# Dilated attention: q and k projections of units 1 to 3 moved from the seven-product pair to direct chunks, with input tiles and pools rearranged to suit

A Trainium2 kernel in Tile, reviewed for correctness before it was run.

## The reference

~~~python
import jax, jax.numpy as jnp
from jax import lax
import numpy as np
D_MODEL = 1024
BATCH = 1
SEQ = 512
DEPTH = 2
N_MIXERS = 2
N_A_LAYERS = (DEPTH + 1) // 2
N_B_LAYERS = DEPTH // 2
RMS_EPS = 1e-6
NEG_INF = -1e30
A_GROUPS = ((128, 1), (512, 4), (2048, 16))
A_N_GROUPS = len(A_GROUPS)
A_HEADS = 16
A_HEAD_DIM = D_MODEL // A_HEADS
A_WIDTH = A_HEADS * A_HEAD_DIM
A_IN_WIDTH = A_N_GROUPS * 3 * A_WIDTH
ROPE_THETA = 10000.0
B_HEADS = 4
B_KEY_DIM = D_MODEL // 2 // B_HEADS
B_VAL_DIM = D_MODEL // B_HEADS
B_QK_WIDTH = B_HEADS * B_KEY_DIM
B_V_WIDTH = B_HEADS * B_VAL_DIM
B_GATE_RANK = 16
B_GATE_TAU = 16.0
B_CHUNK = 64
B_IN_WIDTH = 2 * B_QK_WIDTH + 2 * B_V_WIDTH + 2 * B_GATE_RANK
FFN_HIDDEN = -(-8 * D_MODEL // (3 * 256)) * 256
kernel_name = "hybrid_dilated_attn_gla_encoder"
def rms_norm(x, gain):
    xf = x.astype(jnp.float32)
    y = xf * lax.rsqrt(jnp.mean(xf * xf, axis=-1, keepdims=True) + RMS_EPS)
    return (y * gain.astype(jnp.float32)).astype(x.dtype)
def rope(x, positions):
    half = x.shape[-1] // 2
    inv_freq = ROPE_THETA ** (-jnp.arange(half, dtype=jnp.float32) / half)
    ang = positions.astype(jnp.float32)[:, None] * inv_freq[None, :]
    cos = jnp.cos(ang)[:, None, :]
    sin = jnp.sin(ang)[:, None, :]
    xf = x.astype(jnp.float32)
    x1, x2 = xf[..., :half], xf[..., half:]
    return jnp.concatenate([x1 * cos - x2 * sin, x2 * cos + x1 * sin], axis=-1).astype(x.dtype)
def dilated_window_attention(q, k, v, window, dilation):
    bsz, seq, nh, dh = q.shape
    half = window // (2 * dilation)
    L = seq // dilation
    nb = -(-L // half)
    Lp = nb * half
    def to_phase(t):
        t = t.reshape(bsz, L, dilation, nh, dh)
        return jnp.moveaxis(t, 2, 1).reshape(bsz * dilation, L, nh, dh)
    n = bsz * dilation
    qp = jnp.pad(to_phase(q), ((0, 0), (0, Lp - L), (0, 0), (0, 0))).reshape(n, nb, half, nh, dh)
    def key_blocks(t):
        t = jnp.pad(to_phase(t), ((0, 0), (half, Lp - L + half), (0, 0), (0, 0)))
        t = t.reshape(n, nb + 2, half, nh, dh)
        return jnp.concatenate([t[:, :-2], t[:, 1:-1], t[:, 2:]], axis=2)
    kb = key_blocks(k)
    vb = key_blocks(v)
    tq = jnp.arange(nb)[:, None] * half + jnp.arange(half)[None, :]
    tk = jnp.arange(nb)[:, None] * half + jnp.arange(3 * half)[None, :] - half
    dist = tk[:, None, :] - tq[:, :, None]
    valid = (tk[:, None, :] >= 0) & (tk[:, None, :] < L) & (jnp.abs(dist) <= half)
    scores = jnp.einsum("nbqhd,nbkhd->nbhqk", qp.astype(jnp.float32), kb.astype(jnp.float32)) * (dh ** -0.5)
    scores = jnp.where(valid[None, :, None], scores, NEG_INF)
    m = jnp.max(scores, axis=-1, keepdims=True)
    p = jnp.exp(scores - m)
    l = jnp.sum(p, axis=-1)
    o = jnp.einsum("nbhqk,nbkhd->nbqhd", p, vb.astype(jnp.float32))
    o = o / jnp.moveaxis(l, 2, 3)[..., None]
    lse = jnp.moveaxis(m[..., 0] + jnp.log(l), 2, 3)
    def from_phase(t):
        rest = t.shape[4:]
        t = t.reshape(bsz, dilation, Lp, nh, *rest)[:, :, :L]
        return jnp.moveaxis(t, 1, 2).reshape(bsz, seq, nh, *rest)
    return from_phase(o), from_phase(lse)
def dilated_attention_mixer(h, w_in, q_gain, k_gain, w_out, positions):
    bsz, seq, _ = h.shape
    qkv = (h @ w_in).reshape(bsz, seq, A_N_GROUPS, 3, A_HEADS, A_HEAD_DIM)
    outs, lses = [], []
    for g, (window, dilation) in enumerate(A_GROUPS):
        q = rope(rms_norm(qkv[:, :, g, 0], q_gain[g]), positions)
        k = rope(rms_norm(qkv[:, :, g, 1], k_gain[g]), positions)
        v = qkv[:, :, g, 2]
        o, lse = dilated_window_attention(q, k, v, window, dilation)
        outs.append(o)
        lses.append(lse)
    alpha = jax.nn.softmax(jnp.stack(lses, axis=0), axis=0)
    out = jnp.sum(alpha[..., None] * jnp.stack(outs, axis=0), axis=0)
    return out.reshape(bsz, seq, A_WIDTH).astype(h.dtype) @ w_out
def gla_chunk(q, k, v, log_a, strict):
    bsz, nh, seq, dk = q.shape
    dv = v.shape[-1]
    nc = seq // B_CHUNK
    q = q.astype(jnp.float32).reshape(bsz, nh, nc, B_CHUNK, dk)
    k = k.astype(jnp.float32).reshape(bsz, nh, nc, B_CHUNK, dk)
    v = v.astype(jnp.float32).reshape(bsz, nh, nc, B_CHUNK, dv)
    b = jnp.cumsum(log_a.astype(jnp.float32).reshape(bsz, nh, nc, B_CHUNK, dk), axis=3)
    b_last = b[..., -1:, :]
    q_t = q * jnp.exp(b)
    k_t = k * jnp.exp(-b)
    k_end = k * jnp.exp(b_last - b)
    mask = jnp.tril(jnp.ones((B_CHUNK, B_CHUNK), dtype=bool), k=-1 if strict else 0)
    attn = jnp.where(mask, jnp.einsum("bhncd,bhnsd->bhncs", q_t, k_t), 0.0)
    o_intra = jnp.einsum("bhncs,bhnse->bhnce", attn, v)
    chunk_kv = jnp.einsum("bhncd,bhnce->bhnde", k_end, v)
    decay = jnp.exp(b_last[..., 0, :])
    def step(state, inp):
        kv_n, dec_n = inp
        return dec_n[..., None] * state + kv_n, state
    init = jnp.zeros((bsz, nh, dk, dv), jnp.float32)
    _, s_in = lax.scan(step, init, (jnp.moveaxis(chunk_kv, 2, 0), jnp.moveaxis(decay, 2, 0)))
    s_in = jnp.moveaxis(s_in, 0, 2)
    o_inter = jnp.einsum("bhncd,bhnde->bhnce", q_t, s_in)
    return (o_intra + o_inter).reshape(bsz, nh, seq, dv)
def _heads(t, nh):
    bsz, seq, _ = t.shape
    return t.reshape(bsz, seq, nh, -1).transpose(0, 2, 1, 3)
def gla_mixer(h, w_in, w_gate_f, bias_gate_f, w_gate_b, bias_gate_b, out_gain, w_out):
    bsz, seq, _ = h.shape
    proj = h @ w_in
    cuts = np.cumsum([B_QK_WIDTH, B_QK_WIDTH, B_V_WIDTH, B_V_WIDTH, B_GATE_RANK]).tolist()
    q, k, v, r, zf, zb = jnp.split(proj, cuts, axis=-1)
    q = _heads(q, B_HEADS) * (B_KEY_DIM ** -0.5)
    k = _heads(k, B_HEADS)
    v = _heads(v, B_HEADS)
    log_af = jax.nn.log_sigmoid((zf @ w_gate_f + bias_gate_f).astype(jnp.float32)) / B_GATE_TAU
    log_ab = jax.nn.log_sigmoid((zb @ w_gate_b + bias_gate_b).astype(jnp.float32)) / B_GATE_TAU
    log_af = _heads(log_af, B_HEADS)
    log_ab = _heads(log_ab, B_HEADS)
    o_f = gla_chunk(q, k, v, log_af, strict=False)
    flip = lambda t: jnp.flip(t, axis=2)
    o_b = flip(gla_chunk(flip(q), flip(k), flip(v), flip(log_ab), strict=True))
    o = (o_f + o_b).transpose(0, 2, 1, 3)
    o = rms_norm(o, out_gain).reshape(bsz, seq, B_V_WIDTH)
    o = o * jax.nn.silu(r.astype(jnp.float32))
    return o.astype(h.dtype) @ w_out
def swiglu(h, w_gate_up, w_down):
    g, u = jnp.split(h @ w_gate_up, 2, axis=-1)
    return (jax.nn.silu(g) * u) @ w_down
def setup_inputs(seed: int = 0) -> dict:
    key = jax.random.key(seed)
    ks = jax.random.split(key, 16)
    def nrm(k, shape, scale):
        return jax.random.normal(k, shape, jnp.float32) * scale
    return {
        "x": nrm(ks[0], (BATCH, SEQ, D_MODEL), 1.0),
        "attn_norm": 1.0 + nrm(ks[1], (DEPTH, D_MODEL), 0.02),
        "ffn_norm": 1.0 + nrm(ks[2], (DEPTH, D_MODEL), 0.02),
        "a_w_in": nrm(ks[3], (N_A_LAYERS, D_MODEL, A_IN_WIDTH), D_MODEL ** -0.5),
        "a_q_norm": 1.0 + nrm(ks[4], (N_A_LAYERS, A_N_GROUPS, A_HEAD_DIM), 0.02),
        "a_k_norm": 1.0 + nrm(ks[5], (N_A_LAYERS, A_N_GROUPS, A_HEAD_DIM), 0.02),
        "a_w_out": nrm(ks[6], (N_A_LAYERS, A_WIDTH, D_MODEL), A_WIDTH ** -0.5),
        "b_w_in": nrm(ks[7], (N_B_LAYERS, D_MODEL, B_IN_WIDTH), D_MODEL ** -0.5),
        "b_w_gate_f": nrm(ks[8], (N_B_LAYERS, B_GATE_RANK, B_QK_WIDTH), B_GATE_RANK ** -0.5),
        "b_gate_bias_f": nrm(ks[9], (N_B_LAYERS, B_QK_WIDTH), 0.1),
        "b_w_gate_b": nrm(ks[10], (N_B_LAYERS, B_GATE_RANK, B_QK_WIDTH), B_GATE_RANK ** -0.5),
        "b_gate_bias_b": nrm(ks[11], (N_B_LAYERS, B_QK_WIDTH), 0.1),
        "b_out_norm": 1.0 + nrm(ks[12], (N_B_LAYERS, B_HEADS, B_VAL_DIM), 0.02),
        "b_w_out": nrm(ks[13], (N_B_LAYERS, B_V_WIDTH, D_MODEL), B_V_WIDTH ** -0.5),
        "ffn_w_gate_up": nrm(ks[14], (DEPTH, D_MODEL, 2 * FFN_HIDDEN), D_MODEL ** -0.5),
        "ffn_w_down": nrm(ks[15], (DEPTH, FFN_HIDDEN, D_MODEL), FFN_HIDDEN ** -0.5),
    }
def reference(x, attn_norm, ffn_norm, a_w_in, a_q_norm, a_k_norm, a_w_out, b_w_in, b_w_gate_f, b_gate_bias_f, b_w_gate_b, b_gate_bias_b, b_out_norm, b_w_out, ffn_w_gate_up, ffn_w_down):
    positions = jnp.arange(x.shape[1])
    h = x
    for i in range(DEPTH):
        j = i // N_MIXERS
        hn = rms_norm(h, attn_norm[i])
        if i % N_MIXERS == 0:
            mix = dilated_attention_mixer(hn, a_w_in[j], a_q_norm[j], a_k_norm[j], a_w_out[j], positions)
        else:
            mix = gla_mixer(hn, b_w_in[j], b_w_gate_f[j], b_gate_bias_f[j], b_w_gate_b[j], b_gate_bias_b[j], b_out_norm[j], b_w_out[j])
        h = h + mix.astype(h.dtype)
        h = h + swiglu(rms_norm(h, ffn_norm[i]), ffn_w_gate_up[i], ffn_w_down[i]).astype(h.dtype)
    return h
_drawn_inputs = setup_inputs
def setup_inputs(seed=0):
    import zlib
    import numpy as np
    out = dict(_drawn_inputs(seed))
    spreads = {}
    factors = {'a_q_norm': 8.0,
     'a_k_norm': 8.0,
     'b_gate_bias_f': 3.728,
     'b_gate_bias_b': 3.617,
     'b_out_norm': 5.823}
    for name, (base, spread) in spreads.items():
        noise = np.random.default_rng([zlib.crc32(name.encode()), seed]).standard_normal(out[name].shape)
        drawn = base * np.exp(spread * noise) if base else spread * noise
        out[name] = __import__('jax').numpy.asarray(drawn.astype(out[name].dtype))
    for name, factor in factors.items():
        out[name] = (out[name] * factor).astype(out[name].dtype)
    return out
~~~

## The kernel before

This version passed the check below.

Parts that the change does not touch are left out, as marked.

~~~python
import math
from contextlib import ExitStack, contextmanager
from functools import partial
import numpy as np
import concourse.bacc as _bacc
import concourse.bass as bass
import concourse.tile as tile
from concourse import mybir
from concourse.bass_utils import run_bass_kernel_spmd
from concourse.masks import make_identity
F32 = mybir.dt.float32
F32R = mybir.dt.float32r
AF = mybir.ActivationFunctionType
ALU = mybir.AluOpType
AX = mybir.AxisListType
PSUM = bass.MemoryType.PSUM
DRAM = bass.MemoryType.DRAM
P = 128
D = 1024
S = 512
KT = D // P
NT = S // P
HEADS = 16
HD = 64
HID = 2816
NH = HID // P
EPS = 1e-6
BIG = 1e30
B_HEADS = 4
DV = 256
TAU = 16.0
AHEAD = 100
OUT = 300
class Trunk:
    def __init__(self, ctx, tc, ins):
        self.tc = tc
        self.nc = tc.nc
        self.ins = ins
        base = ctx.enter_context(tc.tile_pool(name="base", bufs=1))
        self.pools = {tag: (base, n) for tag, n in self.BASE.items()}
        self.ps = ctx.enter_context(tc.tile_pool(name="ps", bufs=1, space=PSUM))
        self.dr = ctx.enter_context(tc.tile_pool(name="dr", bufs=1, space=DRAM))
        self.n = 0
    BASE = {"xs": 16, "h": 8, "wf": 2, "wh": 3, "wl": 3, "R": 1, "acc": 1, "sq": 1,
            "cols": 1, "ident": 1, "ones": 1, "eps": 1}
    LOCAL = {"ao": 4, "on": 2, "tab": 2}
    DILATED = {"zx": 4, "wA": 2, "wB": 2, "fa": 1}
    ATTN = {"qk": 16, "v": 8, "zs": 4, "wa": 4, "wb": 2, "sm": 3, "pt": 4, "ob": 2, "masks": 1, "mRc": 1, "ms": 1, "Rc": 1, "ebias": 1, "mst": 1,
            "qv": 2, "qr": 2, "qtmp": 1, "st": 2, "t2": 1, "stn": 2, "st0": 2, "mw": 2, "mL": 5}
    FFN = {"Rc": 4, "wB": 2, "a": NH - KT}
    MIX = {"wA": 4, "sh": 4, "sl": 4, "g": 7}
    GLA = {"qk": 8, "r": 8, "v": 8, "wg": 1, "z": 1, "rs": 2, "A": 2, "qs": 6, "kT": 6, "e": 4, "y": 1, "c": 1, "wa": 4,
           "state": 6, "later": 1, "reset": 1, "Rc": 1, "mid": 2, "full": 4}
    PBUFS = {"pp": 4, "s": 2, "t": 1, "o": 1}
    @contextmanager
    def phase(self, name, bufs):
        outer = self.pools
        with self.tc.tile_pool(name=name, bufs=1, reuse_waits="tile") as pool:
            self.pools = {**outer, **{tag: (pool, n) for tag, n in bufs.items()}}
            yield
        self.pools = outer
    def t(self, tag, shape=(P, S), dt=F32):
        self.n += 1
        pool, bufs = self.pools[tag]
        return pool.tile(list(shape), dt, tag=tag, name=f"{tag}_{self.n}", bufs=bufs)
    def p(self, tag, shape=(P, S)):
        self.n += 1
        return self.ps.tile(list(shape), F32, tag=tag, name=f"p{tag}_{self.n}",
                            bufs=self.PBUFS[tag])
    def consts(self):
        nc, t = self.nc, self.t
        self.cols = t("cols", (P, 48))
        nc.sync.dma_start(self.cols, self.ins["cols"])
        self.ident = t("ident", (P, P))
        make_identity(nc, self.ident)
        nc.scalar.preload_act_table_set("natural_log_exp_and_others")
        self.eps = t("eps", (P, 1))
        nc.vector.memset(self.eps, EPS)
        self.ones = t("ones", (P, P), F32R)
        nc.vector.memset(self.ones.bitcast(F32), 1.0)
    def split(self, src, shape, tag_h, tag_l):
        nc = self.nc
        hi = self.t(tag_h, shape, F32R)
        lo = self.t(tag_l, shape, F32R)
        nc.scalar.activation(hi, src, AF.Copy)
        self.low = nc.vector.tensor_sub(lo, src, hi.bitcast(F32))
        return hi, lo
    def weight(self, dram, cols, tag=None):
        with self.tc.high_priority(offset=AHEAD):
            wf = self.t("wf", (P, cols))
            self.nc.sync.dma_start(wf, dram)
            return self.split(wf, (P, cols), tag or "wh", tag or "wl")
    def mm3(self, out, wh, wl, xh, xl, start, stop):
        mm = self.nc.tensor.matmul
        mm(out, lhsT=wh, rhs=xh, start=start, stop=False)
        mm(out, lhsT=wh, rhs=xl, start=False, stop=False)
        self.multiplied = mm(out, lhsT=wl, rhs=xh, start=False, stop=stop)
    def rsqrt_small(self, out, v, tmp):
        nc = self.nc
        nc.scalar.activation(out, v, AF.Ln)
        nc.scalar.activation(out, out, AF.Exp, scale=-0.5)
        nc.vector.tensor_mul(tmp, out, out)
        nc.vector.tensor_mul(tmp, tmp, v)
        nc.vector.tensor_scalar(tmp, tmp, -0.5, 1.5, op0=ALU.mult, op1=ALU.add)
        nc.vector.tensor_mul(out, out, tmp)
    def rsqrt_wide(self, ss, count, tag):
        nc = self.nc
        r = self.t(tag)
        nc.scalar.activation(r, ss, AF.Ln, scale=1.0 / count, bias=self.eps)
        nc.scalar.activation(r, r, AF.Exp, scale=-0.5)
        v = self.t("e")
        nc.vector.tensor_scalar(v, ss, 1.0 / count, EPS, op0=ALU.mult, op1=ALU.add)
        y2 = self.t("e")
        nc.scalar.activation(y2, r, AF.Square)
        nc.vector.scalar_tensor_tensor(v, v, -0.5, y2, op0=ALU.mult, op1=ALU.mult)
        nc.vector.scalar_tensor_tensor(r, v, 1.5, r, op0=ALU.add, op1=ALU.mult)
        return r
    def gained(self, src, col, width=S):
        nc = self.nc
        xh = self.t("xs", (P, width), F32R)
        xl = self.t("xs", (P, width), F32R)
        nc.scalar.activation(xh, src, AF.Copy, scale=col)
        nc.vector.scalar_tensor_tensor(xl, src, col, xh.bitcast(F32),
                                       op0=ALU.mult, op1=ALU.subtract)
        return xh, xl
    def enter_norm(self, m, src, col):
        nc = self.nc
        self.x[m] = self.gained(src, col)
        self.add_square(m, src)
    def add_square(self, m, src, tag="sq"):
        nc = self.nc
        if m == 0:
            self.acc = self.t("acc")
            nc.scalar.activation(self.acc, src, AF.Square)
        else:
            sq = self.t(tag)
            nc.scalar.activation(sq, src, AF.Square)
            nc.vector.tensor_add(self.acc, self.acc, sq)
    def column_sums(self, ps, src):
        hi, lo = self.split(src, (P, S), "e", "e")
        self.nc.tensor.matmul(ps, lhsT=self.ones, rhs=hi, start=True, stop=False)
        self.nc.tensor.matmul(ps, lhsT=self.ones, rhs=lo, start=False, stop=True)
    def finish_norm(self):
        ss = self.p("s")
        self.column_sums(ss, self.acc)
        return self.rsqrt_wide(ss, D, "R")
    def load_h(self, dram, col0):
        self.h, self.x = [], [None] * KT
        for m in range(KT):
# ... lines 150 to 152 left out
            if col0 is not None:
                self.enter_norm(m, h, self.cols[:, col0 + m:col0 + m + 1])
    def enter_blocks(self, m):
        nc = self.nc
        src, col = self.h[m], self.cols[:, self.col0 + m:self.col0 + m + 1]
        if m < KT // 2:
            x = self.t("a", (P, 2, 256), F32R)
            xh, xl, part = x[:, 0], x[:, 1], src[:, 0:256]
        else:
            xh, xl, part = self.t("a", dt=F32R), self.t("a", dt=F32R), src
        nc.scalar.activation(xh, part, AF.Copy, scale=col)
        nc.vector.scalar_tensor_tensor(xl, part, col, xh.bitcast(F32), op0=ALU.mult, op1=ALU.subtract)
        self.x[m] = (xh, xl)
    def sum_parts(self, m, i, n=1):
        f, hi, lo = self.sums[m]
        self.on_act = self.nc.scalar.activation(hi[:, i:i + n], f[:, i:i + n], AF.Copy)
        self.on_dve = self.nc.vector.tensor_sub(lo[:, i:i + n], f[:, i:i + n], hi[:, i:i + n].bitcast(F32))
    def pair_sums(self, m):
        nc = self.nc
        stt = nc.vector.scalar_tensor_tensor
        upper, lower = (self.cols[:, self.col0 + i:self.col0 + i + 1] for i in (m, m + 4))
        f = self.t("g", (P, 4, 256))
        self.sums[m] = (f, self.t("sh", (P, 4, 256), F32R), self.t("sl", (P, 4, 256), F32R))
        nc.scalar.activation(f[:, 2:4], self.h[m].rearrange("p (a b) -> p a b", b=256), AF.Copy, scale=upper)
        stt(f[:, 0], self.h[m + 4][:, 256:S], lower, f[:, 3], op0=ALU.mult, op1=ALU.subtract)
        self.sum_parts(m, 0)
        stt(f[:, 1], f[:, 0], -1.0, f[:, 2], op0=ALU.mult, op1=ALU.subtract)
        self.sum_parts(m, 1)
    def last_sums(self):
        nc = self.nc
        for m in range(KT // 2):
            f = self.sums[m][0]
            nc.vector.tensor_sub(f[:, 2], f[:, 2], f[:, 3])
            nc.vector.scalar_tensor_tensor(f[:, 3], self.h[m + 4][:, 0:256], self.minus[:, m:m + 1], f[:, 1],
                                           op0=ALU.mult, op1=ALU.subtract)
            self.sum_parts(m, 2, 2)
    def token_norm(self):
        nc = self.nc
        ss = self.p("t")
        for i in range(NT):
            nc.tensor.matmul(ss[:, i:i + 1], lhsT=self.acc[:, i * P:(i + 1) * P], rhs=self.ones[:, 0:1].bitcast(F32),
                             start=True, stop=True)
        v, r, tmp = (self.t("Rc", (P, 256)) for _ in range(3))
        nc.vector.tensor_scalar(v[:, 0:4], ss[:, 0:4], 1.0 / D, EPS, op0=ALU.mult, op1=ALU.add)
        self.rsqrt_small(r[:, 0:4], v[:, 0:4], tmp[:, 0:4])
        nc.vector.tensor_scalar(r[:, 4:8], r[:, 0:4], -1.0, None, op0=ALU.mult)
        return r
    def swiglu(self, layer, col_next, out_projection):
        with self.phase(f"ffn{layer}", self.FFN), self.phase(f"mix{layer}", self.MIX):
            acts = []
            self.col0 = 16 + 8 * layer
            self.x = [None] * KT
            self.sums = [None] * (KT // 2)
            out_projection()
            self.gate_up(layer, acts)
            self.down(layer, acts, col_next)
    def forms(self, dram, own, ahead=0):
# ... lines 210 to 222 left out
        def ready(tag):
            return [self.split(w, (P, 1024), "wh", "wl") for w in raw[tag]]
        def sums(queue=nc.sync):
            load(0, "wA", queue=queue)
            add("wA", 2)
            load(3, "wB", queue=queue)
            raw["wC"] = raw["wB"]
            if not started:
                other_sum()
        def other_sum(queue=nc.sync):
            load(3, "wB", "wA", queue=queue)
            add("wB", 2)
        def first():
            if own and ahead:
                with self.tc.high_priority(offset=OUT):
                    sums(nc.gpsimd)
            if not own:
                load(0, "wA")
                return ready("wA")
            load(0, "wf")
            return ready("wf")
# ... lines 244 to 270 left out
        for step in (first, second, fifth, sixth, third, seventh, fourth):
# ... lines 272 to 274 left out
            yield w
    def product(self, acc, x, w, width, start):
        mm = self.nc.tensor.matmul
        per = 1024 // width
# ... lines 279 to 289 left out
    def gate_up(self, layer, acts):
        nc = self.nc
        ACT, DVE = nc.scalar.activation, nc.vector
# ... lines 293 to 298 left out
        self.kept = self.dr.tile([KT, P, S], F32, name=f"h_dram_{layer}")
# ... lines 300 to 312 left out
        for j in range(6):
# ... lines 314 to 352 left out
            if j == 0:
                R = self.token_norm()
# ... lines 355 to 442 left out
    def attn_consts(self):
# ... lines 444 to 456 left out
        msd = self.dr.tile([S], F32, name="ms_dram")
# ... lines 458 to 500 left out
    def tokens(self, off):
        return lambda k, i: [x[:, off + i * P:off + (i + 1) * P] for x in self.x[k]]
    def qk_chunk(self, kind, u):
        nc = self.nc
        off, rc = (64, 4) if kind == "qk" else (0, 0)
# ... lines 506 to 513 left out
        return self.rotated(kind, rc, copy)
    def rotated(self, kind, rc, source):
        nc = self.nc
        zs = []
# ... lines 518 to 558 left out
    def v_chunk(self, dram, rc, width=S):
        acc = self.chunk_of(dram, self.tokens(0), width)
        out = []
        for i in range(NT):
# ... lines 563 to 565 left out
            out.append(v[:, f:f + width])
            self.nc.scalar.activation(out[i], acc[i][:, 0:width], AF.Copy, scale=self.Rc[:, rc + i:rc + i + 1])
        return out
    def softmax(self, ps, spans, width, mask, stats):
        nc = self.nc
        sm = self.t("sm")
        for b, (lo, hi) in enumerate(spans):
            w = slice(b * width + lo, b * width + hi)
            n, l = stats[b]
            nc.vector.tensor_tensor_reduce(sm[:, w], ps[:, w], mask[:, lo:hi], 1.0, 3e38, ALU.add, ALU.min, n)
            nc.scalar.activation(sm[:, w], sm[:, w], AF.Exp, bias=n, scale=-1.0, accum_out=l)
            if lo > 0:
                nc.gpsimd.memset(sm[:, b * width:b * width + lo], 0.0)
# ... lines 579 to 599 left out
    def finish_local(self, pt, sm):
        pts = self.t("pt")
        self.nc.scalar.activation(pts, pt, AF.Copy)
        return [[pts[:, (2 * b + c) * P:(2 * b + c + 1) * P] for c in range(2)] for b in range(2)]
    def finish_dilated(self, pt, sm):
        nc = self.nc
        s3 = sm[:, 0:320].rearrange("p (b c) -> p b c", b=2)
        pts = self.t("pt", (P, 2, 2, P))
        nc.scalar.activation(pts[:, 0], pt[:, 0:2 * P].rearrange("p (b c) -> p b c", b=2), AF.Copy)
        t2 = self.t("t2", (P, 2, 32))
        for b in range(2):
# ... lines 611 to 623 left out
    def weigh_pending(self):
        if self.pending:
# ... lines 626 to 630 left out
            if then:
                oT = self.t("ob")
                self.nc.scalar.activation(oT, self.po, AF.Copy)
                self.later.append(lambda: then(self.back(oT)))
    def back(self, oT):
        pt = self.p("t")
# ... lines 637 to 643 left out
    def attend_dilated(self, u, k, v, q):
# ... lines 645 to 648 left out
        def store(pr, po):
            ob = self.t("ob")
            nc.scalar.activation(ob, po, AF.Copy)
            od = self.dr.tile([S * P], F32, name=f"o_dram_{u}_{pr}")
            for r in range(4):
                nc.gpsimd.dma_start(od.rearrange("(s r c) -> r s c", r=4, c=4 * P)[r], ob[32 * r:32 * r + 32])
            o_dram.append(od)
        for pr in range(2):
            for i0 in (0, 2):
# ... lines 658 to 675 left out
                pts = self.turned(pss, sms, 2, 160, self.finish_dilated)
                vals = lambda i, c, f: v[i][:, c * 256 + f:c * 256 + f + HD]
                self.pending = pts, vals, pr * P, i0, partial(store, pr) if i0 == 2 else None
        std = self.dr.tile([S * 8], F32, name=f"st_dram_{u}")
# ... lines 680 to 683 left out
    def attend_local(self, u, q, k, v, o_dram, std):
# ... lines 685 to 687 left out
        for pr in range(2):
# ... lines 689 to 692 left out
            for i0 in (0, 2):
                pss = [self.p("s") for _ in range(2)]
                spans = [(64 if i == 0 else 0, 192 if i == 3 else 256) for i in (i0, i0 + 1)]
                for b, (lo, hi) in enumerate(spans):
                    i = i0 + b
                    key0 = i * P - 64 + lo
# ... lines 699 to 708 left out
                c0 = (u if u < 2 else 0) * 256 + pr * P
                vals = lambda i, c, f: v[(i + c) % 4][:, f:f + HD]
                then = partial(self.combine, u, pr, far, st, on) if i0 == 2 else None
                self.pending = pts, vals, c0, i0, then
    def combine(self, u, pr, far, st, on, po):
# ... lines 714 to 716 left out
        w = self.t("mw", (P, 3, NT, 2))
        nc.vector.tensor_tensor(out=w[:, 2], in0=n0, in1=n1, op=ALU.min)
        nc.vector.tensor_sub(w[:, 0], w[:, 2], n0)
        nc.vector.tensor_sub(w[:, 1], w[:, 2], n1)
        nc.scalar.activation(w[:, 0:2], w[:, 0:2], AF.Exp)
        L = self.t("mL", (P, 2, NT, 2))
        nc.vector.tensor_mul(L[:, 0], w[:, 0], l0)
        nc.vector.tensor_mul(L[:, 1], w[:, 1], l1)
        nc.vector.tensor_add(L[:, 0], L[:, 0], L[:, 1])
        nc.vector.reciprocal(L[:, 0], L[:, 0])
        nc.vector.tensor_mul(w[:, 0], w[:, 0], L[:, 0])
        nc.vector.tensor_mul(w[:, 1], w[:, 1], L[:, 0])
        ob = self.t("ob")
        v4 = lambda ap: ap.rearrange("p (j a d) -> p j a d", a=2, d=HD)
        wb = lambda s: w[:, s].unsqueeze(3).to_broadcast([P, NT, 2, HD])
        nc.vector.tensor_mul(v4(ob), v4(po), wb(0))
        nc.vector.tensor_mul(v4(on), v4(on), wb(1))
        nc.vector.tensor_add(ob, ob, on)
        self.later.append(lambda: self.merged(self.back(ob)))
    def merged(self, pt):
        nc = self.nc
        if self.inputs_read:
            self.o.append(self.split(pt, (P, S), "xs", "xs"))
        else:
            ao = self.t("ao")
            nc.scalar.activation(ao, pt, AF.Copy)
            self.o.append(ao)
    def load_x(self, name, pad):
        self.x = []
        for m in range(KT):
            xf = self.t("on", (P, S + pad))
            self.nc.sync.dma_start(xf[:, pad:pad + S], self.ins[name][m])
            if pad:
                self.nc.sync.dma_start(xf[:, 0:64], self.ins[name][m][:, S - 64:S])
            self.x.append(self.gained(xf, self.cols[:, m:m + 1], S + pad))
    def first_tiles(self):
        nc = self.nc
        ready = []
        self.x, self.raw = [], []
        dram = self.ins["a_w_k"][0]
        for m in range(KT):
            xf = self.t("qk")
            nc.sync.dma_start(xf, self.ins["xT_ph"][m])
            wf = self.t("v")
            nc.sync.dma_start(wf, dram[m // 2][:, (m % 2) * S:(m % 2 + 1) * S])
            col = self.cols[:, m:m + 1]
            if m < KT // 2:
                parts = []
                for i, tag in enumerate(("xs", "zx")):
                    x = self.t(tag, (P, 2, 256), F32R)
                    part = xf[:, 256 * i:256 * (i + 1)]
                    nc.scalar.activation(x[:, 0], part, AF.Copy, scale=col)
                    nc.vector.scalar_tensor_tensor(x[:, 1], part, col, x[:, 0].bitcast(F32), op0=ALU.mult, op1=ALU.subtract)
                    parts.append((x[:, 0], x[:, 1]))
            else:
                xh, xl = self.gained(xf, col)
                parts = [(xh[:, 256 * i:256 * (i + 1)], xl[:, 256 * i:256 * (i + 1)]) for i in range(2)]
            self.x.append(parts)
            self.raw.append(xf)
            ready.append(self.split(wf, (P, S), "wh", "wl"))
        return ready
    def split_tokens(self, k, i):
        tok = slice(i % 2 * P, (i % 2 + 1) * P)
        return [x[:, tok] for x in self.x[k][i // 2]]
    def input_sums(self):
        nc = self.nc
        stt = nc.vector.scalar_tensor_tensor
        half = KT // 2
        minus = self.t("mst", (P, 4))
        nc.vector.tensor_scalar(minus, self.cols[:, half:KT], -1.0, None, op0=ALU.mult)
        tags = iter(["xs"] * 4 + ["h"] * 8 + ["R", "acc", "sq", "fa"])
        out = []
        for m in range(half):
            lo = [self.t(next(tags), (P, 2, 256), F32R) for _ in range(2)]
            hi = [self.t(next(tags), (P, 2, 256), F32R) for _ in range(2)]
            raw = [self.t(tag, (P, 2, 256)) for tag in ("pt", "sm")]
            f = [raw[i // 2][:, i % 2] for i in range(4)]
            upper, lower = self.raw[m], self.raw[half + m]
            nc.scalar.activation(raw[1], upper.rearrange("p (a b) -> p a b", b=256), AF.Copy,
                                 scale=self.cols[:, m:m + 1])
            stt(f[0], lower[:, 256:S], self.cols[:, half + m:half + m + 1], f[3], op0=ALU.mult, op1=ALU.subtract)
            stt(f[1], f[0], -1.0, f[2], op0=ALU.mult, op1=ALU.subtract)
            nc.vector.tensor_sub(f[2], f[2], f[3])
            stt(f[3], lower[:, 0:256], minus[:, m:m + 1], f[1], op0=ALU.mult, op1=ALU.subtract)
            for i in range(2):
                nc.scalar.activation(hi[i], raw[i], AF.Copy)
                nc.vector.tensor_sub(lo[i], raw[i], hi[i].bitcast(F32))
            out.append([(hi[i // 2][:, i % 2], lo[i // 2][:, i % 2]) for i in range(4)])
        self.raw = None
        x = self.x
        self.forms_of_x = [[x[m][0] for m in range(half)], [x[half + m][0] for m in range(half)],
                           [x[half + m][1] for m in range(half)]] + [[out[m][i] for m in range(half)] for i in range(4)]
    def pair_forms(self, first, second):
        def load(tag, dram):
            tiles = []
            for i in range(2):
                w = self.t(tag, (P, 1024))
                self.nc.sync.dma_start(w, dram[i])
                tiles.append(w)
            return tiles
        def add(tiles, dram):
            for i in range(2):
                self.nc.gpsimd.dma_start(tiles[i], dram[i], accum_op=ALU.add)
        def ready(tiles):
            return [self.split(w, (P, 1024), "wh", "wl") for w in tiles]
        def steps():
            a = load("wA", first[0:2])
            add(a, second[0:2])
            yield ready(load("wf", first[0:2]))
            b = load("wB", second[2:4])
            w = ready(a)
            add(a, second[2:4])
            yield w
            yield ready(a)
            add(a, first[2:4])
            w = ready(b)
            add(b, second[0:2])
            yield w
            yield ready(b)
            yield ready(load("wf", first[2:4]))
            yield ready(a)
        gen = steps()
        for _ in range(7):
            with self.tc.high_priority(offset=AHEAD):
                w = next(gen)
            yield w
    def pair(self, first, second, tile_of, scale):
        nc = self.nc
        A11, A12, A22, S1, S2, S3, S4 = self.forms_of_x
        w = self.pair_forms(first, second)
        b1 = [self.p("pp") for _ in range(2)]
        b3 = [self.p("pp") for _ in range(2)]
        out = [[None] * NT for _ in range(2)]
        def copy(dst, src, c, i):
            nc.scalar.activation(dst, src, AF.Copy, scale=scale(c, i))
            return dst
        self.product(b1, A11, next(w), S, True)
        for i in range(2):
            out[0][i] = copy(tile_of(0, i), b1[i], 0, i)
        self.product(b3, S1, next(w), S, True)
        for i in range(2):
            out[1][2 + i] = copy(tile_of(1, 2 + i), b3[i], 1, 2 + i)
        self.product(b1, S2, next(w), S, False)
        for i in range(2):
            out[1][i] = copy(tile_of(1, i), b1[i], 1, i)
        self.product(b3, S4, next(w), S, False)
        for i in range(2):
            e = out[1][i]
            nc.vector.scalar_tensor_tensor(e, b3[i], scale(1, i), e, op0=ALU.mult, op1=ALU.add)
        self.product(b1, S3, next(w), S, False)
        for i in range(2):
            e = out[1][2 + i]
            t = copy(self.t("zs"), b1[i], 1, 2 + i)
            nc.vector.tensor_add(e, e, t)
        yield out[1]
        self.product(b3, A12, next(w), S, True)
        for i in range(2):
            e = out[0][i]
            nc.vector.scalar_tensor_tensor(e, b3[i], scale(0, i), e, op0=ALU.mult, op1=ALU.add)
        self.product(b1, A22, next(w), S, False)
        for i in range(2):
            out[0][2 + i] = copy(tile_of(0, 2 + i), b1[i], 0, 2 + i)
        yield out[0]
    def qk_pair(self, u):
        early = lambda c, i: self.t("zx" if (c == 0) == (i < 2) else "zs")
        sums = self.pair(self.ins["a_w_k"][u], self.ins["a_w_q"][u], early, lambda c, i: (1.0, -1.0)[c])
        z = next(sums)
        q = self.rotated("q", 0, lambda i: z[i])
        z = next(sums)
        k = self.rotated("k", 0, lambda i: z[i])
        return k, q
    def v_pair(self, u):
        scale = lambda c, i: (self.Rc, self.minus_Rc)[c][:, i:i + 1]
        sums = self.pair(self.ins["a_w_v"][u], self.ins["a_w_v"][u + 1], lambda c, i: self.t("v"), scale)
        second, first = next(sums), next(sums)
        return first, second
    def attention(self):
        self.masks = None
        self.pending = None
        self.later = []
        with self.phase("attn", self.ATTN):
            far = []
            with self.phase("dilated", self.DILATED):
                self.ready = self.first_tiles()
                k = self.qk_chunk("k", 0)
                self.input_sums()
                q = self.qk_chunk("q", 0)
                v = self.v_pair(0)
                far.append(self.attend_dilated(0, k, v[0], q))
                k, q = self.qk_pair(1)
                far.append(self.attend_dilated(1, k, v[1], q))
                k, q = self.qk_pair(2)
                v = self.v_pair(2)
                far.append(self.attend_dilated(2, k, v[0], q))
                k, q = self.qk_pair(3)
                far.append(self.attend_dilated(3, k, v[1], q))
                self.forms_of_x = None
            local = self.phase("local", self.LOCAL)
            local.__enter__()
            self.tables({"qk": ((0, 0), (1, 0))}, 1, "on", "tab")
            self.load_x("xT", 64)
            qk = [self.qk_chunk("qk", 0)]
            v = [self.v_chunk(self.ins["a_w_v0"], 8)] * 2
            self.o = []
            self.inputs_read = False
            for u in range(2):
                qk.append(self.qk_chunk("qk", u + 1))
                self.attend_local(u, *qk[u], v[u], *far[u])
            for u in (2, 3):
                v.append(self.v_chunk(self.ins["a_w_v0b"][u - 2], 8, 256))
                if u == 3:
                    self.o = [self.split(e, (P, S), "xs", "xs") for e in self.o]
                    self.inputs_read = True
                self.attend_local(u, *qk[u], v[u], *far[u])
                if u == 2:
                    qk.append(self.qk_chunk("qk", 3))
            while self.pending or self.later:
                self.run_later()
                self.weigh_pending()
            self.load_h(self.ins["xT"], None)
            local.__exit__(None, None, None)
    def project(self, m, w, c0, xs):
        ps = self.p("pp")
        for k, x in enumerate(xs):
            c = slice((c0 + k) * P, (c0 + k + 1) * P)
            self.mm3(ps, w[0][:, c], w[1][:, c], *x, k == 0, k == len(xs) - 1)
        self.nc.vector.tensor_add(self.h[m], ps, self.h[m])
    def out_attention(self):
        half = KT // 2
        for part in range(2):
            for t in range(half):
                w = self.weight(self.ins["a_w_out"][part, t], 1024)
                for i, m in enumerate((half + t, t)):
                    self.project(m, w, half * i, self.o[half * part:half * (part + 1)])
                    if part:
                        self.enter_blocks(m)
                if part:
                    self.pair_sums(t)
    def out_gla(self):
        for m in range(KT // 2):
# ... lines 957 to 963 left out
    def gla_body(self):
        nc = self.nc
        ACT, DVE = nc.scalar.activation, nc.vector
        lin = self.linear
        R = self.finish_norm()
# ... lines 969 to 971 left out
        wz3 = wz.rearrange("p (k c) -> p k c", c=32)
        ACT(wzs[:, :, 0:32], wz3, AF.Copy)
        DVE.tensor_sub(wzs[:, :, 32:64], wz3, wzs[:, :, 0:32].bitcast(F32))
        pz = self.p("pp")
        for k in range(KT):
            xh, xl = self.x[k]
            if k > 0:
                nc.tensor.matmul(pz[0:32], lhsT=wzs[:, k, 0:32], rhs=xl, start=False, stop=False)
            nc.tensor.matmul(pz[0:64], lhsT=wzs[:, k], rhs=xh, start=k == 0, stop=k == KT - 1)
            if k == 0:
                nc.tensor.matmul(pz[0:32], lhsT=wzs[:, k, 0:32], rhs=xl, start=False, stop=False)
        wgf = self.t("wf", (96, 1024))
        for i in range(3):
            nc.sync.dma_start(wgf[32 * i:32 * i + 32], self.ins["b_w_gate"])
        wg = self.t("wg", (96, 1024), F32R)
        ACT(wg, wgf, AF.Copy)
        DVE.tensor_sub(wg[64:96], wgf[64:96], wg[64:96].bitcast(F32))
        zl = self.t("y")
# ... lines 990 to 994 left out
        for r in (0, 64):
            ACT(z[r:r + 32], zf[0:32], AF.Copy)
        DVE.tensor_sub(z[32:64], zf[0:32], z[0:32].bitcast(F32))
        reset = self.t("reset")
# ... lines 999 to 1012 left out
        def vals(half, visit):
            acc = self.chunk_of(self.ins["b_w_v"][half], lambda kk, i: [x[:, i * P:(i + 1) * P] for x in self.x[kk]], visit=visit)
            for i in range(NT):
                vt = self.t("v")
                ACT(vt, acc[i], AF.Copy, scale=Rc[:, i:i + 1])
                v.append(vt)
        def gates(h):
            pss = [self.p("t"), self.p("o")]
            for d, ps in enumerate(pss):
                col = slice(d * S + h * P, d * S + (h + 1) * P)
                nc.tensor.matmul(ps, lhsT=wg[:, col], rhs=z, start=True, stop=True)
            return [weights(h, d, ps) for d, ps in enumerate(pss)]
        def gate(h, d, ps):
            bias = self.cols[:, 32 + 4 * d + h:33 + 4 * d + h]
            e = self.t("e")
            ACT(e, ps, AF.Abs, bias=bias)
            ACT(e, e, AF.Exp, scale=-1.0)
            ACT(e, e, AF.Ln, bias=1.0)
            y = self.t("y")
# ... lines 1032 to 1034 left out
            step = 1 if d == 0 else -1
            DVE.tensor_tensor_scan(c[:, ::step], reset, e[:, ::step], 0.0, ALU.mult, ALU.add)
            return c
        def weights(h, d, ps):
            c = gate(h, d, ps)
            v4 = lambda ap: ap.rearrange("p (n t) -> p n t", t=P)
            c4 = v4(c)
            near, mid, end = (slice(0, 64), 63, 127) if d == 0 else (slice(64, P), 64, 0)
# ... lines 1043 to 1046 left out
            DVE.tensor_add(f[:, here], c4[:, here, end], m[:, there])
            ACT(f[:, here], f[:, here], AF.Exp, scale=-1.0 / TAU)
            DVE.tensor_sub(c4[:, :, near], c4[:, :, near], m.unsqueeze(2).to_broadcast([P, 4, 64]))
            qt, kt = self.t("qs"), self.t("wa")
            ACT(kt, c, AF.Exp, scale=1.0 / TAU)
            ACT(qt, c, AF.Exp, scale=-1.0 / TAU)
            DVE.tensor_mul(kt, kt, k[h])
            DVE.tensor_mul(qt, qt, q[h])
# ... lines 1055 to 1057 left out
        def decay(qt, kt, kE, f, here):
# ... lines 1059 to 1066 left out
            kT = self.t("kT")
            ACT(kT[:, span], pt[:, span], AF.Copy)
            return pa, qt, kT, f
        def scores(fwd, bwd):
            pf, *fwd = decay(*fwd)
            A = self.t("A")
            ACT(A, pf, AF.Copy)
            pb, *bwd = decay(*bwd)
            blocks = lambda ap: ap.rearrange("p (n c) -> p n c", c=P)
            DVE.copy_predicated(blocks(A), later.unsqueeze(1).to_broadcast([P, NT, P]),
                                blocks(pb))
            return A, fwd, bwd
        def states(h, fwd, bwd):
            banks = [self.p("s"), self.p("s"), self.p("t")]
            work = []
            for d, (_, kT, _) in enumerate((fwd, bwd)):
                steps = list(range(NT - 1) if d == 0 else range(NT - 1, 0, -1))
                sums = [banks[d][:, 0:DV], banks[d][:, DV:S], banks[2][:, d * DV:(d + 1) * DV]]
                work.append(list(zip(steps, sums)))
                for i, pk in work[d]:
                    nc.tensor.matmul(pk, lhsT=kT[:, i * P:(i + 1) * P],
                                     rhs=v[4 * (h // 2) + i][:, (h % 2) * DV:(h % 2 + 1) * DV], start=True, stop=True)
            out = []
            for d, (_, _, full) in enumerate((fwd, bwd)):
                prev, at = None, [None] * NT
                for i, pk in work[d]:
                    nxt = self.t("state", (P, DV))
                    if prev is None:
                        ACT(nxt, pk, AF.Copy)
                    else:
                        DVE.scalar_tensor_tensor(nxt, prev, full[:, i:i + 1], pk, op0=ALU.mult, op1=ALU.add)
                    prev = nxt
                    at[i + 1 if d == 0 else i - 1] = nxt
                out.append(at)
            return out
        def core(h, A, fwd, bwd):
# ... lines 1103 to 1106 left out
            for e in range(2):
                col = (h % 2) * DV + e * P
                for i in range(NT):
                    mm(pos[e][:, tok[i]], lhsT=v[4 * (h // 2) + i][:, col:col + P], rhs=A[:, tok[i]], start=i == 0, stop=False)
# ... lines 1111 to 1178 left out
def host(x, attn_norm, ffn_norm, a_w_in, a_q_norm, a_k_norm, a_w_out, b_w_in, b_w_gate_f, b_gate_bias_f,
         b_w_gate_b, b_gate_bias_b, b_out_norm, b_w_out, ffn_w_gate_up, ffn_w_down):
    def blocks(w):
        k, n = w.shape
        return np.ascontiguousarray(w.reshape(k // P, P, n // P, P).transpose(2, 1, 0, 3).reshape(n // P, P, k))
    def col(v):
        return v.reshape(-1, P).T
    a = {}
# ... lines 1187 to 1193 left out
    w = a_w_in[0].reshape(D, 3, 3, 4, 256)
    def chunks(parts):
        n = [np.ascontiguousarray(np.concatenate(p, axis=1).reshape(4, 2, P, 512).transpose(0, 2, 1, 3)).reshape(4, P, 1024)
             for p in parts]
# ... lines 1198 to 1242 left out
def build(arrays, phases=("attn", "ffn0", "gla", "ffn1")):
    nc = _bacc.Bacc("TRN2", target_bir_lowering=False, num_devices=1)
    ins = {n: nc.dram_tensor(f"in_{n}_dram", v.shape, F32, kind="ExternalInput").ap() for n, v in arrays.items()}
    out = nc.dram_tensor("out_0_dram", (KT, P, S), F32, kind="ExternalOutput").ap()
# ... lines 1247 to 1271 left out
~~~

## The change

In the dilated phase, q and k of units 1 to 3 are now projected by `qk_chunk`, as unit 0 already was. The seven-product block scheme stays only for the v pairs. The direct chunks need all eight input tiles in both token halves until unit 3, so every split input now lives in the sixteen `xs` slots. The block sums move into `h`, `R`, `acc`, `sq` and five `fa` slots, which replace the four `zx` slots at no extra space.

~~~diff
--- before.py
+++ after.py
@@ -43,9 +43,9 @@
         self.n = 0
     BASE = {"xs": 16, "h": 8, "wf": 2, "wh": 3, "wl": 3, "R": 1, "acc": 1, "sq": 1,
             "cols": 1, "ident": 1, "ones": 1, "eps": 1}
     LOCAL = {"ao": 4, "on": 2, "tab": 2}
-    DILATED = {"zx": 4, "wA": 2, "wB": 2, "fa": 1}
+    DILATED = {"wA": 2, "wB": 2, "fa": 5}
     ATTN = {"qk": 16, "v": 8, "zs": 4, "wa": 4, "wb": 2, "sm": 3, "pt": 4, "ob": 2, "masks": 1, "mRc": 1, "ms": 1, "Rc": 1, "ebias": 1, "mst": 1,
             "qv": 2, "qr": 2, "qtmp": 1, "st": 2, "t2": 1, "stn": 2, "st0": 2, "mw": 2, "mL": 5}
     FFN = {"Rc": 4, "wB": 2, "a": NH - KT}
     MIX = {"wA": 4, "sh": 4, "sl": 4, "g": 7}
@@ -758,21 +758,10 @@
             xf = self.t("qk")
             nc.sync.dma_start(xf, self.ins["xT_ph"][m])
             wf = self.t("v")
             nc.sync.dma_start(wf, dram[m // 2][:, (m % 2) * S:(m % 2 + 1) * S])
-            col = self.cols[:, m:m + 1]
-            if m < KT // 2:
-                parts = []
-                for i, tag in enumerate(("xs", "zx")):
-                    x = self.t(tag, (P, 2, 256), F32R)
-                    part = xf[:, 256 * i:256 * (i + 1)]
-                    nc.scalar.activation(x[:, 0], part, AF.Copy, scale=col)
-                    nc.vector.scalar_tensor_tensor(x[:, 1], part, col, x[:, 0].bitcast(F32), op0=ALU.mult, op1=ALU.subtract)
-                    parts.append((x[:, 0], x[:, 1]))
-            else:
-                xh, xl = self.gained(xf, col)
-                parts = [(xh[:, 256 * i:256 * (i + 1)], xl[:, 256 * i:256 * (i + 1)]) for i in range(2)]
-            self.x.append(parts)
+            xh, xl = self.gained(xf, self.cols[:, m:m + 1])
+            self.x.append([(xh[:, 256 * i:256 * (i + 1)], xl[:, 256 * i:256 * (i + 1)]) for i in range(2)])
             self.raw.append(xf)
             ready.append(self.split(wf, (P, S), "wh", "wl"))
         return ready
     def split_tokens(self, k, i):
@@ -783,9 +772,9 @@
         stt = nc.vector.scalar_tensor_tensor
         half = KT // 2
         minus = self.t("mst", (P, 4))
         nc.vector.tensor_scalar(minus, self.cols[:, half:KT], -1.0, None, op0=ALU.mult)
-        tags = iter(["xs"] * 4 + ["h"] * 8 + ["R", "acc", "sq", "fa"])
+        tags = iter(["h"] * 8 + ["R", "acc", "sq"] + ["fa"] * 5)
         out = []
         for m in range(half):
             lo = [self.t(next(tags), (P, 2, 256), F32R) for _ in range(2)]
             hi = [self.t(next(tags), (P, 2, 256), F32R) for _ in range(2)]
@@ -876,16 +865,8 @@
         self.product(b1, A22, next(w), S, False)
         for i in range(2):
             out[0][2 + i] = copy(tile_of(0, 2 + i), b1[i], 0, 2 + i)
         yield out[0]
-    def qk_pair(self, u):
-        early = lambda c, i: self.t("zx" if (c == 0) == (i < 2) else "zs")
-        sums = self.pair(self.ins["a_w_k"][u], self.ins["a_w_q"][u], early, lambda c, i: (1.0, -1.0)[c])
-        z = next(sums)
-        q = self.rotated("q", 0, lambda i: z[i])
-        z = next(sums)
-        k = self.rotated("k", 0, lambda i: z[i])
-        return k, q
     def v_pair(self, u):
         scale = lambda c, i: (self.Rc, self.minus_Rc)[c][:, i:i + 1]
         sums = self.pair(self.ins["a_w_v"][u], self.ins["a_w_v"][u + 1], lambda c, i: self.t("v"), scale)
         second, first = next(sums), next(sums)
@@ -902,14 +883,15 @@
                 self.input_sums()
                 q = self.qk_chunk("q", 0)
                 v = self.v_pair(0)
                 far.append(self.attend_dilated(0, k, v[0], q))
-                k, q = self.qk_pair(1)
+                k, q = (self.qk_chunk(kind, 1) for kind in "kq")
                 far.append(self.attend_dilated(1, k, v[1], q))
-                k, q = self.qk_pair(2)
+                k = self.qk_chunk("k", 2)
                 v = self.v_pair(2)
+                q = self.qk_chunk("q", 2)
                 far.append(self.attend_dilated(2, k, v[0], q))
-                k, q = self.qk_pair(3)
+                k, q = (self.qk_chunk(kind, 3) for kind in "kq")
                 far.append(self.attend_dilated(3, k, v[1], q))
                 self.forms_of_x = None
             local = self.phase("local", self.LOCAL)
             local.__enter__()
~~~

## The check

The check is the build for the chip, then a run in the instruction-level simulator with its race detector on. The run must end, and the outputs must be finite and agree with the reference within bounds. The ways it can end:

A. it passes
B. a data race: two accesses to the same memory (SBUF, PSUM or DRAM) that nothing orders, a PSUM bank conflict among them
C. a semaphore race: a wait that different increments can meet, or an increment or clear that is not ordered with a wait and can change what the wait sees
D. deadlock or hang: instructions wait on each other for ever, whether the build finds the cycle, the simulator stops, or the run times out
E. NaN or inf turns up in an output or on the way
F. wrong values: finite, but they differ from the reference by more than the check allows
G. a read of memory that was never written or still holds another tile's data, or an access out of bounds
H. the build refuses the kernel: no space, an operand or instruction that the hardware rules do not allow, or a check of the builder such as low-precision accumulation
I. the chip stops the program with an error

## The review, before the run

**Slots of the split inputs.** `first_tiles` now calls `gained` for eight tiles. That takes 8 × 2 = 16 `xs` tiles, and `"xs": 16` covers them exactly. The next user of `xs` is `load_x` in the local phase, which comes after `qk_chunk("q", 3)` in code. Its first writes therefore wait only on earlier matmuls. The block sums no longer ask for `xs`, which would otherwise have been a certain slot cycle.

**Slots of the block sums.** `input_sums` draws four tags on each of four trips, 16 in all. The list gives 8 `h` + 3 (`R`, `acc`, `sq`) + 5 `fa` = 16, so the iterator cannot run dry. No tag exceeds its count. The last reader is `v_pair(2)`, while `load_h` comes after the local units.

**Space.** `DILATED` loses four `zx` slots and gains four `fa` slots of the same 2 KiB per partition. The pool does not grow. The visible users of `zx` (`first_tiles` and `qk_pair`) are both gone.

**Layout of the forms.** `x[m][0]` for m < 4 was a pair from a (P,2,256) tile. It is now a pair of 256-column slices of `xh` and `xl`. Tiles m ≥ 4 already had that form and already fed `product`, `split_tokens` and `forms_of_x`.

**Weights and signs.** The host could have stored altered weights for the pair, so the algebra was expanded. With S1 = A22−A21, S2 = A21−A22−A11 and S4 = −A12−S2, the second output times −1 gives A11·B12 + A12·B22. The first output's lower half gives A21·B11 + A22·B21. Both use plain weights, so `a_w_k[u]` and `a_w_q[u]` can be used directly. The pair also indexes four 1024-wide blocks per u, the layout that `first_tiles` reads for unit 0.

**Reuse of `qk`.** A chunk should make four [128, 512] tiles. Unit 2 takes slots of earlier units, whose scores precede it in code. Unit 3 likewise takes slots of earlier units. The eight raw inputs end at `input_sums`, as before.

**Reuse of `v`, and the new order in unit 2.** `v_pair(2)` needs the slots of `v[1]`, whose last reader is the pending product of `attend_dilated(1)`. If that product is emitted only inside `attend_dilated(2)`, it now comes after the q chunk. The q chunk waits for `pp` banks, those wait for the v copies, and those wait for the pending product.

This closes into a cycle only if the product itself needs something behind q. It reads finished `pts` and old `v`. It adds into `self.po`, which the i0 = 0 half should already have opened, since the copy-out happens only when `then` is set at i0 = 2. It is therefore ready and can be scheduled early. The old order also placed it after `v_pair(2)`.

**PSUM.** Banks are 4 + 2 + 1 + 1 = 8, unchanged. A chunk and a pair each use four `pp` banks in turn.

**Copies and weight staging.** `zs` has four slots. A chunk takes four and the v pair two, one after another. `wf`, `wh` and `wl` are handed over in code order. Chunk-to-pair was already exercised by `qk_chunk("q", 0)` followed by `v_pair(0)`.

**Synchronisation.** No manual semaphore or raw address is added. Tile orders all the new accesses. The accumulating DMAs into `wA` and `wB` are unchanged code and merely run fewer times.

**Numerics.** Direct products avoid the cancellation of the block sums in q and k, so the error should shrink.

**Least trust.** The omitted body of `qk_chunk` must drop `self.ready` after its first use. If it selects those tiles by `kind == "k"` alone, `qk_chunk("k", 1)` would read the `wh` tiles of unit 0. Keeping them in an attribute, with `"q"` and `"qk"` sharing the function, suggests that they are consumed once. The unit 2 order comes second.

Chances: A 86%, B 1%, C 1%, D 5%, E 0.5%, F 2%, G 2%, H 2%, I 0.5%.

Forecast: A.

## The result

The version deadlocked.

~~~text
DeadlockException: Deadlock detected!
Tile on_701_3569 (needed by I-3570, InstDMACopy from kernel.py::748) is waiting for a slot of tag 'on' of pool 'local' (bufs=2); all of that tag's slots are held by on_693_3550, on_698_3562.
Tile xs_699_3565 (needed by I-3567, InstActivation from kernel.py::122) is waiting for a slot of tag 'xs' of pool 'base' (bufs=16); all of that tag's slots are held by xs_13_97, xs_14_98, xs_19_109, xs_20_110, xs_25_121, xs_26_122, xs_31_133, xs_32_134, xs_37_145, xs_38_146, xs_43_157, xs_44_158, xs_49_169, xs_50_170, xs_7_85, xs_8_86.
Tile v_480_2392 (needed by I-2393, InstActivation from kernel.py::840) is waiting for a slot of tag 'v' of pool 'attn' (bufs=8); all of that tag's slots are held by v_194_800, v_195_802, v_444_2164, v_445_2166, v_452_2206, v_453_2208, v_458_2242, v_459_2244.
Tile ppp_484_2398 (needed by I-2412, InstMatmult from kernel.py::494) is waiting for a slot of tag 'pp' of pool 'ps' (bufs=4); all of that tag's slots are held by ppp_432_2118, ppp_433_2119, ppp_482_2396, ppp_483_2397.
Tile wh_496_2492 (needed by I-2494, InstActivation from kernel.py::85) is waiting for a slot of tag 'wh' of pool 'base' (bufs=3); all of that tag's slots are held by wh_487_2402, wh_490_2432, wh_493_2462.
Tile wf_573_2900 (needed by I-2901, InstDMACopy from kernel.py::91) is waiting for a slot of tag 'wf' of pool 'base' (bufs=2); all of that tag's slots are held by wf_495_2490, wf_570_2870.
If the tiles on a line above must be live at the same time, raise bufs= for their tag or give some of them another tag.
  line 1249, in kernel: nc = build(arrays)
  line 1229, in build: with tile.TileContext(nc) as tc, ExitStack() as ctx:
~~~

## The repair

A later version passed the same check. Against the failing version:

~~~diff
--- before.py
+++ after.py
@@ -880,21 +880,20 @@
             with self.phase("dilated", self.DILATED):
                 self.ready = self.first_tiles()
                 k = self.qk_chunk("k", 0)
                 self.input_sums()
                 q = self.qk_chunk("q", 0)
                 v = self.v_pair(0)
                 far.append(self.attend_dilated(0, k, v[0], q))
                 k, q = (self.qk_chunk(kind, 1) for kind in "kq")
                 far.append(self.attend_dilated(1, k, v[1], q))
-                k = self.qk_chunk("k", 2)
+                k, q = (self.qk_chunk(kind, 2) for kind in "kq")
                 v = self.v_pair(2)
-                q = self.qk_chunk("q", 2)
                 far.append(self.attend_dilated(2, k, v[0], q))
                 k, q = (self.qk_chunk(kind, 3) for kind in "kq")
                 far.append(self.attend_dilated(3, k, v[1], q))
                 self.forms_of_x = None
             local = self.phase("local", self.LOCAL)
             local.__enter__()
             self.tables({"qk": ((0, 0), (1, 0))}, 1, "on", "tab")
             self.load_x("xT", 64)
             qk = [self.qk_chunk("qk", 0)]
~~~

## Why

**The lines.** In `attention`, unit 2 now runs `k = self.qk_chunk("k", 2)`, `v = self.v_pair(2)`, `q = self.qk_chunk("q", 2)`, then `attend_dilated(2, ...)`. Before the change, `qk_pair(2)` produced both k and q ahead of `v_pair(2)`.

**Placing the tiles.** `pair` opens with `b1` and `b3`, which are `pp` tiles 432 to 435. Next come two `wA`, two `wf` and four split tiles, 436 to 443. Counting on through `pair_forms` puts the `v` tiles at 444/445, 452/453, 458/459 and 480/481. These match the six `v` tiles that hold slots and the waiter `v_480`. So `v_480` is `out[0][2]`, the last group of `v_pair(2)`, whose copy empties `b1`. The q chunk follows with banks 482 to 485.

**The cycle, in code order.**
1. The copy into `v_480` has no slot. Six slots hold tiles of `v_pair(2)` itself. The other two hold `v_194` and `v_195`, which by the shown code come from `v_pair(0)`: `first_tiles` ends at number 52, and no other shown code takes `v` before `v_pair(2)`.
2. Without that copy, `b1` (`ppp_432`, `ppp_433`) stays full. The q chunk comes later. It received the two banks that `b3` gave up (482, 483), but `ppp_484` waits for `b1`. That is the ordinary direction, a later tile behind an earlier one.
3. `v_194` and `v_195` wait for their last reader. `attend_dilated(1)` ends by leaving `self.pending` with `i0 == 2`, a half product that reads two `v` tiles, by the pattern `v[i]` with i = 2 and 3. Since their two slots are still held, it must be emitted at a later `weigh_pending`, behind the q chunk. This is an earlier tile waiting on later code, and here it never resolved.

So the copy waits for the pending product, which sits behind q; q waits for `b1`; and `b1` waits for the copy.

**The other lines of the message follow from this.** `wh_487`, `wh_490` and `wh_493` belong to the stuck q chunk. `wf_495` cannot be split until a `wh` slot frees. The sixteen `xs` slots still hold the tiles of `first_tiles` (numbers 7 to 50), which q of unit 2 and both chunks of unit 3 must read. So `load_x` stalls on `xs`, and `on` behind it. More `bufs` for those tags would not break the cycle.

**The repair.** One reordering, `k, q = (self.qk_chunk(kind, 2) for kind in "kq")` ahead of `v_pair(2)`, with the later q line deleted. q now takes and returns its `pp` banks before `v_pair(2)` claims them. When the last two copies of `v_pair(2)` stall for `v` slots, unit 2 already has k and q. The pending product can then run, free the two slots and let the copies go. The edge from q to `b1` is gone, so this is a cure and does not merely silence the check. The repair leaves the `xs`, `h` and `fa` rearrangement, the removal of `zx` and the direct chunks of units 1 and 3 as they were, so none of these is at fault.

**What stays open.** The bodies of `turned` and `weigh_pending` are not fully shown. Why the scheduler could not pull the product ahead of the q chunk is therefore not visible. In the repaired order the product still comes after `v_pair(2)` in code, and that version passes, so the work that holds it back must lie at or behind q. Issuing the pending product before `v_pair(2)` might also work; not run.

## On a chip

No harm reaches a chip, because the build stops while Tile assigns slots on leaving its context (`with tile.TileContext(nc) as tc`), so no program exists to run. This rests on the tool's message and traceback.

## The review in hindsight

The review found the exact place and then closed it wrongly. It traced q to the `pp` banks, the banks to the `v` copies and the copies to the pending product. It then dismissed the loop with "It is therefore ready and can be scheduled early. The old order also placed it after `v_pair(2)`."

The second sentence is true but no defence. The removed line `k, q = self.qk_pair(2)` stood before `v = self.v_pair(2)`, so in the old order nothing that needed `pp` was printed between `v_pair(2)` and the product. The change put a four-bank chunk in that gap.

The first sentence assumed that the product was ready, and that this was enough for it to overtake a blocked chunk on the same engine. No shown line supported that. With `"v": 8`, `"pp": 4` and the copies into `out[0][2 + i]` as the last readers of `b1`, the safe conclusion was that the version depended on an unproven reordering. D deserved far more than 5%. The review also ranked `self.ready` above this order in its least trusted places; that suspicion did not come true.

## What to carry to other kernels

When a change moves one producer past another, list the slots the earlier one still holds when it stalls, and ask whether the moved one needs them. Look hardest at tiles whose last reader is deferred work, such as a pending product emitted in the next unit: check whether code between the stall and that reader needs anything the stalled code holds. That the old order also waited on the deferred reader proves nothing unless the code in between is the same. In a long deadlock message, find the line where an earlier tile waits on a later reader; the other lines may only be consequences.
